# A change to a kernel

A Trainium2 kernel in Tile for eight cores. Each change is traced through the code before it is run; then its result is given, and at the end why.

## The inputs

From the reference program:

~~~python
D_MODEL = 1024
BATCH = 1
SEQ = 512
DEPTH = 2
N_A_LAYERS = DEPTH // 2
N_B_LAYERS = DEPTH - N_A_LAYERS
HEAD_DIM = 128
GDN_HEADS = 6
GDN_WIDTH = GDN_HEADS * HEAD_DIM
CONV_WIDTH = 4
CHUNK = 64
FOX_HEADS = 6
FOX_WIDTH = FOX_HEADS * HEAD_DIM
Q_BLOCK = 128
MEM_LEN = 256
MEM_HEADS = 4
MEM_HEAD_DIM = 64
MEM_WIDTH = MEM_HEADS * MEM_HEAD_DIM
MIX_WIDTH = GDN_WIDTH + MEM_WIDTH
A_IN_WIDTH = 4 * GDN_WIDTH + 2 * GDN_HEADS + MEM_WIDTH
B_IN_WIDTH = FOX_WIDTH + MEM_WIDTH
KV_WIDTH = 2 * FOX_WIDTH + FOX_HEADS
FFN_HIDDEN = 2816
EPS = 1e-6
NEG_INF = -1e30
kernel_name = "yoco_gdn_fox_macaron_memory"
~~~

The reference program's inputs, by name, type and shape, before any split over the cores:

~~~text
x: bfloat16 [1, 512, 1024]
mem: bfloat16 [1, 256, 1024]
ffn1_norm: bfloat16 [2, 1024]
ffn1_w_gate_up: bfloat16 [2, 1024, 5632]
ffn1_w_down: bfloat16 [2, 2816, 1024]
mix_norm: bfloat16 [2, 1024]
ffn2_norm: bfloat16 [2, 1024]
ffn2_w_gate_up: bfloat16 [2, 1024, 5632]
ffn2_w_down: bfloat16 [2, 2816, 1024]
gdn_w_in: bfloat16 [1, 1024, 3340]
gdn_conv: bfloat16 [1, 4, 2304]
gdn_A_log: bfloat16 [1, 6]
gdn_dt_bias: bfloat16 [1, 6]
gdn_out_norm: bfloat16 [1, 128]
fox_w_in: bfloat16 [1, 1024, 1024]
w_out: bfloat16 [2, 1024, 1024]
mem_norm: bfloat16 [1024]
mem_w_kv: bfloat16 [2, 1024, 512]
kv_norm: bfloat16 [1024]
kv_w: bfloat16 [1024, 1542]
kv_b_f: bfloat16 [6]
final_norm: bfloat16 [1024]
~~~

## The kernel

This version passes the check below. Parts that the changes do not touch are left out, as marked.

~~~python
import numpy as np
from concourse import mybir, bass
BF = mybir.dt.bfloat16
F16 = mybir.dt.float16
F32 = mybir.dt.float32
ALU = mybir.AluOpType
ACT = mybir.ActivationFunctionType
AX = mybir.AxisListType
EPS = 1e-6
SC = 64.0
ALLC = ("core_a", "core_b", "hbm")
G8 = [list(range(8))]
def input_shard_spec():
    return {
        "ffn1_w_down": (None, ALLC, None),
        "ffn2_w_down": (None, ALLC, None),
        "w_out": (None, None, ALLC),
    }
def _tables():
    i = np.arange(128)
    upper = (i[:, None] <= i[None, :]).astype(np.float32)
    mu = np.where(i[None, :] > i[:, None], 1e30, 0.0).astype(np.float32)
# ... lines 23 to 26 left out
    for l in range(7):
        same = (i[:, None] >> (l + 1)) == (i[None, :] >> (l + 1))
        m = same & (((i[:, None] >> l) & 1) == 1) & (((i[None, :] >> l) & 1) == 0)
        mats.append(m)
    c16 = np.concatenate([np.asarray(m, np.float32) for m in mats], axis=1)
    return c32, c16, cb
class Planned:
    def __init__(self, plan, name, eng):
        self._plan, self._name, self._eng = plan, name, eng
    def __getattr__(self, op):
        fn = getattr(self._eng, op)
        def call(*a, **k):
            out = a[0] if a else k["out"]
            n = 1
            for d in out.shape[1:]:
                n *= d
            if self._name == "PE":
                f32 = any(x is not None and x.dtype == F32 for x in (k.get("lhsT"), k.get("rhs")))
                c = max(n, 64) * (4 if f32 else 1) * 0.52
            elif self._name == "ACT":
                c = 130 + 0.85 * n
            elif self._name == "DVE":
                c = 70 + 0.75 * n
            else:
                c = 150 + n
            self._plan.op(self._name, c)
            return self._plan.anchor(self._name, fn(*a, **k))
        return call
class Plan:
    def __init__(self, nc):
        self.tensor = Planned(self, "PE", nc.tensor)
        self.vector = Planned(self, "DVE", nc.vector)
        self.scalar = Planned(self, "ACT", nc.scalar)
        self.gpsimd = Planned(self, "POOL", nc.gpsimd)
        self.sync = nc.sync
        self.clk = dict(PE=0.0, DVE=0.0, ACT=0.0, POOL=0.0)
        self.events = {}
        self.streams = []
        self.dep = self.pe_end = 0.0
        self.last = None
        self.arrival = self.last_pe = None
    def op(self, eng, cost):
        start = max(self.clk[eng], self.dep if self.last in (eng, None) else self.dep + 90)
        self.clk[eng] = end = start + cost
        if eng == "PE":
            self.pe_end = end
        self.dep = max(self.dep, end)
        self.last = eng
    def anchor(self, eng, ins):
        if self.arrival is not None and eng in self.arrival and self.last_pe is not None:
            self.arrival.discard(eng)
            self.tc.add_manual_dep(
                ins.ins,
                self.last_pe.name,
                mybir.DependencyInfo(mybir.DependencyClass.NoSync, mybir.DependencyReason.DATA),
                reason="arrival",
            )
        if eng == "PE":
            self.last_pe = ins.ins
        return ins
    def arrived(self, *engs):
        self.arrival = set(engs)
    def spawn(self, gen, prio, delay=0.0):
        self.streams.append([self.clk["PE"] + delay, prio, gen, None])
    def fire(self, name, delay=0.0):
        self.events[name] = self.dep + delay
    def run(self):
        while self.streams:
            now = self.clk["PE"]
            best = None
            for st in self.streams:
                if st[3] is not None:
                    if st[3] not in self.events:
                        continue
                    st[0], st[3] = max(st[0], self.events[st[3]]), None
                key = (max(st[0], now), st[1])
                if best is None or key < best[0]:
                    best = (key, st)
            st = best[1]
            if best[0][0] > now:
                self.clk["PE"] = best[0][0]
            self.dep = self.pe_end = st[0]
            self.last = None
            try:
                r = next(st[2])
            except StopIteration:
                self.streams.remove(st)
                continue
            if r is None:
                st[0] = self.pe_end
            elif isinstance(r, tuple):
                st[0] = max(self.pe_end, r[0])
            elif isinstance(r, str):
                st[3] = r
            else:
                st[0] = self.dep + 90 + r
class K:
    def __init__(self, tc, ins, outs):
        self.tc, self.nc, self.ins, self.out = tc, tc.nc, ins, outs[0]
    def run(self):
        tc, nc = self.tc, self.nc
        with tc.sbuf_pool(name="wts", bufs=1) as self.wp, tc.sbuf_pool(name="cst", bufs=1) as self.cp, tc.sbuf_pool(
            name="work", bufs=1
        ) as self.sp, tc.psum_pool(name="pmm", bufs=1) as self.pp:
            self.load()
            self.alloc_comm()
            self.real = nc
            self.nc = self.pl = Plan(nc)
            with tc.collective(
                replica_groups=G8,
                shared_outs=[b[:] for b in self.shared],
                sems=self.nsems,
            ) as cc:
                self.cc = cc
                self.semi = 0
                self.body()
    def sb(self, shape, dt, tag, bufs=1):
        return self.sp.tile(shape, dt, name=tag, tag=tag, bufs=bufs)
    def mm(self, shape=None, dt=F32, bufs=4):
        return self.pp.tile(shape or [128, 512], dt, name="mm", tag="mm", bufs=bufs)
    def sm(self, shape, dt=F32):
        return self.pp.tile(shape, dt, name="sm", tag="sm", bufs=4)
    def sem(self):
        s = self.cc.sems[self.semi]
        self.semi += 1
        return s
    def load(self):
# ... lines 154 to 162 left out
        T16 = nc.inline_tensor(t16.astype(np.float16), name="tab16")
        TB = nc.inline_tensor(tb.astype(ml_dtypes.bfloat16), name="tabb")
        self.x = cp.tile([128, 4, 1024], BF, name="x")
        xv = ins["x"][0].rearrange("(t p) f -> p t f", p=128)
        identb = cp.tile([128, 128], BF, name="identb")
        self.identb = identb
        a.dma_start(out=identb[:], in_=TB[:, 0:128])
        rows0 = cp.tile([8, 128], BF, name="rows0")
        self.rows0 = rows0
        a.dma_start(out=rows0[:], in_=ins["ffn1_norm"][0].rearrange("(k p) -> k p", p=128))
        for c in range(2):
            q.dma_start(out=self.x[:, c : c + 1, :], in_=xv[:, c : c + 1, :])
        self.wgu, self.wd = {}, {}
        self.later = []
        self.defer = False
        def put(out, src):
            if self.defer:
                self.later.append((out, src))
            else:
                q.dma_start(out=out, in_=src)
        def ffn(l, w, pieces):
            slot = "z" if (l, w) in ((0, 1), (1, 2)) else f"{w}{l}"
            gu = wp.tile([128, 8, 704], BF, name=f"wgu{slot}", tag=f"wgu{slot}")
            d = wp.tile([128, 3, 1024], BF, name=f"wd{slot}", tag=f"wd{slot}")
            src = ins[f"ffn{w}_w_gate_up"][l].rearrange("(k p) c -> p k c", p=128)
            n = 8 // pieces
            for i in range(pieces):
                ks = slice(i * n, (i + 1) * n)
                put(gu[:, ks, 0:352], src[:, ks, bass.ds(pid * 352, 352)])
                put(gu[:, ks, 352:704], src[:, ks, bass.ds(pid * 352 + 2816, 352)])
            if (l, w) == (0, 1):
                put(self.x[:, 2:4, :], xv[:, 2:4, :])
            sd = ins[f"ffn{w}_w_down"][l]
            put(d[:, 0:2, :], sd[0:256, :].rearrange("(m p) c -> p m c", p=128))
            put(d[0:96, 2, :], sd[256:352, :])
            self.wgu[(w, l)], self.wd[(w, l)] = gu, d
        ffn(0, 1, 4)
        c16 = cp.tile([128, 8, 128], F16, name="c16")
        put(c16[:], T16[:, :].rearrange("p (a b) -> p a b", a=8))
        self.ident = c16[:, 0, :]
        self.lmask = c16[:, 1:8, :]
        rows = cp.tile([49, 128], BF, name="rows")
        for jj, (nm, l) in enumerate((("ffn1_norm", 0), ("ffn1_norm", 1), ("mem_norm", None), ("kv_norm", None))):
            src = ins[nm] if l is None else ins[nm][l]
            put(rows[8 * jj : 8 * jj + 8, :], src.rearrange("(k p) -> k p", p=128))
        put(rows[32:34, :], ins["mix_norm"][:, bass.ds(pid * 128, 128)])
        put(rows[34:36, :], ins["ffn2_norm"][:, bass.ds(pid * 128, 128)])
# ... lines 210 to 216 left out
        xo = cp.tile([128, 4, 128], BF, name="xo")
        put(xo[:], xv[:, :, bass.ds(pid * 128, 128)])
        self.xo = xo
        c32 = cp.tile([128, 2, 128], F32, name="c32")
        put(c32[:], T32[:, :].rearrange("p (a b) -> p a b", a=2))
        self.U, self.MU = c32[:, 0, :], c32[:, 1, :]
        cmb = cp.tile([128, 2, 128], BF, name="cmb")
# ... lines 224 to 226 left out
        self.wgd = wp.tile([128, 8, 512], BF, name="wgd")
        for s in (1, 0, 2, 3):
            put(self.wgd[:, :, s * 128 : s * 128 + 128], gw[:, :, bass.ds(hd * 128 + 768 * s, 128)])
        self.wqab = wp.tile([128, 8, 66], BF, name="wqab")
# ... lines 231 to 233 left out
        self.scl = cp.tile([128, 3], BF, name="scl")
# ... lines 235 to 237 left out
        self.fgain = cp.tile([128, 128], BF, name="fgain")
        put(self.fgain[:], ins["final_norm"][bass.ds(pid * 128, 128)].partition_broadcast(128))
        self.defer = True
        self.mem = cp.tile([128, 2, 1024], BF, name="mem")
        put(self.mem[:], ins["mem"][0].rearrange("(t p) f -> p t f", p=128))
        self.wmk = wp.tile([128, 8, 128], BF, name="wmk")
        self.wmv = wp.tile([128, 8, 128], BF, name="wmv")
        for l in range(2):
            mw = ins["mem_w_kv"][l].rearrange("(k p) c -> p k c", p=128)
            put(self.wmk[:, :, l * 64 : l * 64 + 64], mw[:, :, bass.ds(mh * 64, 64)])
            put(self.wmv[:, :, l * 64 : l * 64 + 64], mw[:, :, bass.ds(mh * 64 + 256, 64)])
        self.wo, self.wom = {}, {}
        def wout(l):
            m = wp.tile([128, 6, 128], BF, name=f"wo{l}")
            e = wp.tile([64, 4, 128], BF, name=f"wom{l}")
            put(m[:], ins["w_out"][l, 0:768, :].rearrange("(k p) c -> p k c", p=128))
            put(e[:], ins["w_out"][l, 768:1024, :].rearrange("(k p) c -> p k c", p=64))
            self.wo[l], self.wom[l] = m, e
        self.early = len(self.later)
        wout(0)
        ffn(0, 2, 1)
        kw = ins["kv_w"].rearrange("(k p) c -> p k c", p=128)
        self.wkv = wp.tile([128, 8, 257], BF, name="wkv")
        put(self.wkv[:, :, 0:128], kw[:, :, bass.ds(hd * 128, 128)])
        put(self.wkv[:, :, 128:256], kw[:, :, bass.ds(hd * 128 + 768, 128)])
        put(self.wkv[:, :, 256:257], kw[:, :, bass.ds(hd + 1536, 1)])
        ffn(1, 1, 1)
        fw = ins["fox_w_in"][0].rearrange("(k p) c -> p k c", p=128)
        self.wfq = wp.tile([128, 8, 192], BF, name="wfq")
        put(self.wfq[:, :, 0:128], fw[:, :, bass.ds(hd * 128, 128)])
        put(self.wfq[:, :, 128:192], fw[:, :, bass.ds(mh * 64 + 768, 64)])
        wout(1)
        self.load_last = lambda: ffn(1, 2, 1)
    def alloc_comm(self):
        cp = self.cp
        self.a2a = [cp.tile([128, 8, 256], F16, name=f"a2a{t}") for t in range(2)]
        self.grs = [None, None]
        self.ag = [cp.tile([128, 8, 258], F16, name=f"ag{t}") for t in range(2)]
        self.agm = self.a2a
        self.agq = [cp.tile([64, 8, 256], F16, name=f"agq{t}") for t in range(2)]
        self.shared = [*self.a2a, *self.ag, *self.agq]
        self.nsems = 2 * (4 * 2 + 2 * 3)
    def gather(self, dst, src):
        s = self.sem()
        inc = self.cc.remote_dma_broadcast_einops(dst, src, remote_sem=s, repeat="R p f -> S p R f")
        self.cc.wait_inc(s, inc, acquire=[dst])
    def scatter(self, dst, src):
        s = self.sem()
        inc = self.cc.remote_dma_broadcast_einops(dst, src, remote_sem=s, rearrange="R p S f -> S p R f")
        self.cc.wait_inc(s, inc, acquire=[dst])
    def rsqrt(self, out, src, inv, eps, tag):
        nc = self.nc
        n = src.shape[-1]
        tmp = self.sb([128, n], F32, tag + "_t", 2)
        nc.vector.tensor_scalar(tmp[:], src, inv, eps, ALU.mult, ALU.add)
        nc.gpsimd.tensor_tensor(out, tmp[:], self.mhalf[:, 0:n], ALU.pow)
    def row_bcast(self, ps, col):
        for c in range(2):
            self.nc.tensor.matmul(
                ps[:, c, :], lhsT=col[:, c : c + 1].to_broadcast([128, 128]), rhs=self.ident, start=True, stop=True
            )
    def body(self):
        pl = self.pl
        pl.tc = self.tc
        self.consts0()
        pl.spawn(self.half(0), 0)
        pl.spawn(self.half(1), 1, 11500.0)
        pl.spawn(self.g_consts(), -2, 15000.0)
        pl.run()
    def g_loads(self, late):
        for out, src in self.later[self.early :] if late else self.later[: self.early]:
            n = 1
            for d in out.shape[1:]:
                n *= d
            rate = 330.0 if out.shape[-1] >= 256 else 170.0
            self.pl.arrived("POOL")
            self.nc.gpsimd.memset(out[(slice(0, 1),) * len(out.shape)], 0.0)
            self.nc.sync.dma_start(out=out, in_=src)
            yield out.shape[0] * n * 2 / rate + 200.0
    def g_consts(self):
        self.consts()
        yield
        self.own_h(0)
        yield (19000.0,)
        self.own_h(1)
        self.pl.spawn(self.g_memkv(), 1.5, 4000.0)
    def half(self, t):
        pl = self.pl
        yield from self.g_init(t)
        yield from self.g_ffn(t, 1, 0)
        if t == 0:
            pl.spawn(self.g_loads(False), -1, 2500.0)
        else:
            self.load_last()
        yield 2600
        yield from self.g_post(t, 32)
        if t == 1:
            pl.spawn(self.g_loads(True), -1)
        yield from self.g_gdn_proj(t)
        pl.spawn(self.g_memattn(t, 0, self.gd[0]), 3)
        yield from self.g_gdn_chain(t)
        yield 2400
        yield f"m0{t}"
        yield from self.g_wout(t, 0, 34)
        if t == 0:
            pl.spawn(self.g_fold(), 4)
        yield from self.g_ffn(t, 2, 0)
        yield 2600
        yield from self.g_post(t, None)
        yield "fold"
        yield from self.g_kv(t)
        yield from self.g_ffn(t, 1, 1)
        yield 2600
        yield from self.g_post(t, 33)
        yield from self.g_fox(t)
        yield 2400
        yield f"m1{t}"
        yield from self.g_wout(t, 1, 35)
        yield from self.g_ffn_last(t)
        yield 2600
        yield from self.g_final(t)
    def consts0(self):
        nc, cp = self.nc, self.cp
        self.mhalf = cp.tile([128, 4], F32, name="mhalf")
        nc.vector.memset(self.mhalf[:], -0.5)
        self.ones = cp.tile([128, 1], BF, name="ones")
        nc.vector.memset(self.ones[:], 1.0)
        ps = self.sm([128, 8], BF)
        nc.tensor.transpose(ps[:], self.rows0[:], self.identb[0:8, 0:8])
        self.gain0 = cp.tile([128, 8], F32, name="gain0")
        nc.vector.tensor_scalar(self.gain0[:], ps[:], 1.0 / SC, None, ALU.mult)
        self.h = cp.tile([128, 512], F32, name="h")
        self.u0 = [cp.tile([128, 8, 256], F16, name=f"u{t}") for t in range(2)]
        self.u = [u[:] for u in self.u0]
        self.rb, self.rs, self.pend = [None, None], [None, None], [None, None]
    def consts(self):
        nc, cp = self.nc, self.cp
        ps = self.sm([128, 49], BF)
        nc.tensor.transpose(ps[:], self.rows[:], self.identb[0:49, 0:49])
        self.gain = cp.tile([128, 49], F32, name="gain")
        nc.vector.tensor_copy(self.gain[:], ps[:])
        self.gsc = cp.tile([128, 4], F32, name="gsc")
        nc.vector.tensor_scalar(self.gsc[:], self.gain[:, 32:36], 1.0 / SC, None, ALU.mult)
        self.diag = cp.tile([128, 12, 128], F16, name="diag")
        for j in range(12):
            nc.vector.tensor_scalar(self.diag[:, j, :], self.ident, self.gain[:, 37 + j : 38 + j], None, ALU.mult)
        self.U16 = cp.tile([128, 128], F16, name="U16")
        nc.gpsimd.tensor_copy(self.U16[:], self.U)
        self.ghalf = cp.tile([128, 1], F32, name="ghalf")
        nc.vector.tensor_scalar(self.ghalf[:], self.gain[:, 36:37], 0.5, None, ALU.mult)
        self.xq = cp.tile([128, 3, 516], F16, name="xq")
        nc.vector.memset(self.xq[:, :, 0:3], 0.0)
        self.negA = cp.tile([128, 1], F32, name="negA")
        nc.scalar.activation(self.negA[:], self.scl[:, 0:1], ACT.Exp)
        nc.vector.tensor_scalar(self.negA[:], self.negA[:], -1.0, None, ALU.mult)
        self.scf = cp.tile([128, 2], F32, name="scf")
        nc.vector.tensor_copy(self.scf[:], self.scl[:, 1:3])
        self.fg = cp.tile([128, 128], F32, name="fg")
        nc.vector.tensor_scalar(self.fg[:], self.fgain[:], 1.0 / SC, None, ALU.mult)
# ... lines 397 to 409 left out
    def own_h(self, t):
        nc = self.nc
        ps = self.sm([128, 2, 128], BF)
        for c in range(2):
            nc.tensor.transpose(ps[:, c, :], self.xo[:, 2 * t + c, :], self.identb[:])
        nc.vector.tensor_copy(self.h[:, 256 * t : 256 * t + 256], ps[:].rearrange("p a b -> p (a b)"))
    def transpose_in(self, dst, xs, gain, ident, dt):
        nc = self.nc
        for kk in range(2):
# ... lines 419 to 423 left out
            for k in range(4):
                kg = 4 * kk + k
                gcol = gain[:, kg : kg + 1]
                if k % 2:
                    nc.scalar.activation(dst[:, kg, :], ps[:, k, :], ACT.Copy, scale=gcol)
                else:
                    nc.vector.tensor_scalar(dst[:, kg, :], ps[:, k, :], gcol, None, ALU.mult)
    def rstd(self, t, tot):
        nc = self.nc
        tmp = self.sb([128, 2], F32, "rn_t", 2)
        nc.vector.tensor_scalar(tmp[:], tot, 1.0 / (1024 * SC * SC), EPS / (SC * SC), ALU.mult, ALU.add)
        r16 = self.sb([128, 2], F16, f"rsb{t}", 2)
        nc.gpsimd.tensor_tensor(r16[:], tmp[:], self.mhalf[:, 0:2], ALU.pow)
        rs = self.sb([128, 2], F32, f"rsf{t}", 1)
        nc.gpsimd.tensor_tensor(rs[:], tmp[:], self.mhalf[:, 0:2], ALU.pow)
        self.rs[t] = rs
        self.pend[t] = r16
    def rbc(self, t):
        if self.pend[t] is None:
            return
        r16, self.pend[t] = self.pend[t], None
        nc = self.nc
        ps = self.sm([128, 2, 128])
        self.row_bcast(ps, r16)
        rb = self.sb([128, 256], F32, f"rb{t}", 1)
        nc.scalar.copy(rb[:], ps[:].rearrange("p a b -> p (a b)"))
        self.rb[t] = rb
    def g_memkv(self):
        nc, cp = self.nc, self.cp
        ss = self.sb([128, 2], F32, "ss", 2)
        for c in range(2):
            junk = self.sb([128, 1024], F16, "t1", 2)
            nc.scalar.activation(junk[:], self.mem[:, c, :], ACT.Square, accum_out=ss[:, c : c + 1])
        rs = self.sb([128, 2], F32, "rs", 2)
        self.rsqrt(rs[:], ss[:], 1.0 / 1024, EPS, "r0")
        xs = self.mem[:].bitcast(F16)
        yield 0
        for c in range(2):
            nc.vector.tensor_scalar(xs[:, c, :], self.mem[:, c, :], rs[:, c : c + 1], None, ALU.mult)
        mT = self.mT = cp.tile([128, 8, 256], F16, name="mT")
        self.transpose_in(mT, xs, self.gain[:, 16:24], self.ident, F16)
        yield
        ps = self.mm([128, 256])
        for k in range(8):
            nc.tensor.matmul(ps[:], lhsT=self.wmk[:, k, :], rhs=mT[:, k, :], start=k == 0, stop=k == 7)
        self.kmT = cp.tile([64, 2, 256], F16, name="kmT")
        nc.scalar.mul(self.kmT[:, 0, :], ps[0:64, :], 0.125)
        nc.scalar.mul(self.kmT[:, 1, :], ps[64:128, :], 0.125)
        yield
        ps = self.mm([128, 2, 128])
        for c in range(2):
            for k in range(8):
                nc.tensor.matmul(
                    ps[:, c, :], lhsT=mT[:, k, c * 128 : c * 128 + 128], rhs=self.wmv[:, k, :], start=k == 0, stop=k == 7
                )
        self.vm = cp.tile([128, 2, 128], F16, name="vm")
        nc.scalar.copy(self.vm[:], ps[:])
        self.pl.fire("mk")
        yield
    def norm_u(self, t):
        nc = self.nc
        ag = self.ag[t]
        ssv = ag[:].bitcast(BF)[:, :, 256:258].rearrange("p r c -> p c r")
        tot = self.sb([128, 2], F32, "tot", 2)
        nc.vector.tensor_reduce(tot[:], ssv, AX.X, ALU.add)
        self.rstd(t, tot[:])
        self.u[t] = ag[:, :, 0:256]
    def g_act(self, t, w, l):
# ... lines 492 to 496 left out
        def mms(ps, m, s, ks, first, last):
            M = 128 if m < 2 else 96
            o = s * 352 + m * 128
            for k in ks:
                nc.tensor.matmul(
                    ps[0:M, s, :],
                    lhsT=g[:, k, o : o + M],
                    rhs=u[:, k, :],
                    start=k == 0 and first,
                    stop=k == 7 and last,
                    skip_group_check=True,
                )
        def gate(ps, m):
            M = 128 if m < 2 else 96
            self.rbc(t)
            rb = self.rb[t]
            gt = self.sb([128, 256], F32, "gt", 2)
            nc.vector.tensor_tensor(gt[0:M, :], ps[0:M, 0, :], rb[0:M, :], ALU.mult)
            th = self.sb([128, 256], F32, "th", 2)
            nc.scalar.activation(th[0:M, :], gt[0:M, :], ACT.Tanh, scale=0.5)
            sg = self.sb([128, 256], F16, f"sg{t}", 2)
            nc.vector.scalar_tensor_tensor(sg[0:M, :], th[0:M, :], 1.0, gt[0:M, :], ALU.add, ALU.mult)
            return sg
        def up(ps, m, sg):
            M = 128 if m < 2 else 96
            nc.vector.tensor_tensor(act[0:M, m, :], sg[0:M, :], ps[0:M, 1, :], ALU.mult)
# ... lines 523 to 545 left out
    def g_ffn(self, t, w, l):
        nc = self.nc
        act = yield from self.g_act(t, w, l)
        d = self.wd[(w, l)]
        snd = self.x[:, 2 * t : 2 * t + 2, :].bitcast(F16).rearrange("p a (b c) -> p (a b) c", b=4)
        pss = [self.mm([128, 2, 256]) for _ in range(3)]
        def down(f2, m):
            M = 128 if m < 2 else 96
            for f in range(2):
                fo = (2 * f2 + f) * 128
                nc.tensor.matmul(
                    pss[f2][:, f, :],
                    lhsT=d[0:M, m, fo : fo + 128],
                    rhs=act[0:M, m, :],
                    start=m == 0 and f == 0,
                    stop=m == 2,
                    skip_group_check=True,
                )
        def evac(f2):
            if f2 == 1:
                nc.vector.tensor_copy(snd[:, 2 * f2 : 2 * f2 + 2, :], pss[f2][:])
            else:
                nc.scalar.copy(snd[:, 2 * f2 : 2 * f2 + 2, :], pss[f2][:])
        for m in range(2):
            for f2 in range(3):
                down(f2, m)
            yield
        for f2 in range(3):
            down(f2, 2)
            evac(f2)
        yield
        pss.append(self.mm([128, 2, 256]))
        for m in range(3):
            down(3, m)
        evac(3)
        self.scatter(self.a2a[t][:], snd)
    def reduce8(self, src, tag):
        nc = self.nc
        t1 = self.sb([128, 4, 256], F16, "t1", 2)
        nc.vector.tensor_tensor(t1[:], src[:, 0:4, :], src[:, 4:8, :], ALU.add)
        t2 = self.sb([128, 2, 256], F16, "th", 2)
        nc.vector.tensor_tensor(t2[:], t1[:, 0:2, :], t1[:, 2:4, :], ALU.add)
        t3 = self.sb([128, 256], F32, "t3", 2)
        nc.vector.tensor_tensor(t3[:], t2[:, 0, :], t2[:, 1, :], ALU.add)
        return t3
    def g_send(self, t, grow):
        nc = self.nc
        hs = self.h[:, 256 * t : 256 * t + 256]
        msg = self.sb([128, 258], F16, f"msg{t}", 1)
        sq = self.sb([128, 256], BF, f"sq{t}", 1)
        nc.scalar.activation(sq[:], hs, ACT.Square)
        yield 0
        if grow is None:
            nc.vector.tensor_scalar(msg[:, 0:256], hs, 1.0 / SC, None, ALU.mult)
        else:
            nc.vector.tensor_scalar(msg[:, 0:256], hs, self.gsc[:, grow - 32 : grow - 31], None, ALU.mult)
        ps = self.sm([128, 2])
        for c in range(2):
            nc.tensor.matmul(ps[:, c : c + 1], lhsT=sq[:, c * 128 : c * 128 + 128], rhs=self.ones[:], start=True, stop=True)
        nc.vector.tensor_copy(msg[:, 256:258].bitcast(BF), ps[:])
        self.gather(self.ag[t][:], msg[:])
        yield 2400
        self.pl.arrived("DVE", "PE")
        self.norm_u(t)
        yield
    def g_post(self, t, grow):
        nc = self.nc
        self.pl.arrived("DVE")
        t3 = self.reduce8(self.a2a[t], "f")
        rb = self.rb[t]
        nc.vector.scalar_tensor_tensor(t3[:], t3[:], 0.25, rb[:], ALU.mult, ALU.mult)
        hs = self.h[:, 256 * t : 256 * t + 256]
        nc.vector.tensor_tensor(hs, t3[:], hs, ALU.add)
        yield 0
        yield from self.g_send(t, grow)
    def g_softplus(self, out, x, tag):
        nc = self.nc
        n = x.shape[-1]
        def tl(k):
            return self.sb([128, n], F32, f"{tag}{k}", 2)
        V = nc.vector
# ... lines 627 to 632 left out
        for _ in range(2):
# ... lines 634 to 639 left out
            V.tensor_tensor(w[:], w[:], q[:], ALU.add)
        V.scalar_tensor_tensor(out, x, 0.0, w[:], ALU.max, ALU.add)
    def g_memattn(self, t, l, qm):
        nc = self.nc
# ... lines 644 to 653 left out
        nm = self.sb([128, 2], F32, f"nm{t}", 1)
        nc.vector.tensor_reduce(nm[:], lg[:], AX.X, ALU.max, negate=True)
        P = self.mem[:, t, 0:512].bitcast(F16).rearrange("p (a b) -> p a b", a=2)
        su = self.sb([128, 2], F32, f"msu{t}", 1)
# ... lines 658 to 669 left out
        PT = self.mem[:, t, 512:1024].bitcast(F16).rearrange("p (a b) -> p a b", a=2)
# ... lines 671 to 677 left out
        self.gather(self.agq[t][:], mo[:])
        self.pl.fire(f"m{l}{t}", 2400)
    def g_gdn_proj(self, t):
        nc = self.nc
# ... lines 682 to 711 left out
        S = small()
        yield
        o = 3 + 256 * t
        rbb = rb[:].unsqueeze(1).to_broadcast([128, 2, 256])
        for b in range(2):
            ps = self.mm([128, 2, 256])
# ... lines 718 to 742 left out
    def g_gdn_chain(self, t):
        nc = self.nc
        qm, be, gr, zs = self.gd
        def T(shape, dt, tag, bufs=1):
            return self.sb(shape, dt, f"{tag}{t}", bufs)
# ... lines 748 to 750 left out
        for c in range(2):
# ... lines 752 to 759 left out
            nc.scalar.activation(ty[:], y[:], ACT.Tanh, scale=0.5)
            ys.append((y, ty))
            yield
        grs = self.grs[t]
# ... lines 764 to 769 left out
        for dst, mask in ((gb, None), (g1, self.MUb), (g2, self.MLb)):
            for c in range(2):
                for x in range(2):
                    nc.tensor.matmul(
                        dst[:, c, :],
                        lhsT=grs[:, x, c : c + 1].to_broadcast([128, 128]),
                        rhs=self.U16[:],
                        start=x == 0,
                        stop=x == 1 and mask is None,
                    )
                if mask is not None:
                    nc.tensor.matmul(dst[:, c, :], lhsT=self.identb[:], rhs=mask, start=False, stop=True)
        for c in range(2):
            y, ty = ys[c]
            nc.vector.scalar_tensor_tensor(sy[:, c], ty[:], 1.0, y[:], ALU.add, ALU.mult)
            for s in range(2):
                j2 = self.sb([128, 128], BF, "junk2", 2)
                nc.scalar.activation(j2[:], sy[:, c, s, :], ACT.Square, accum_out=ssq[:, 2 * c + s : 2 * c + s + 1])
        yield
        gc = T([128, 2], F32, "gc")
        nc.vector.tensor_copy(gc[:], gcp[:])
        ngc = T([128, 2], F32, "ngc")
        nc.vector.tensor_scalar(ngc[:], gc[:], -1.0, None, ALU.mult)
        dec = T([128, 2], F32, "dec")
        nc.vector.tensor_tensor(dec[:], gb[:, :, 127], gc[:], ALU.subtract)
        yield
        rqk = T([128, 4], F32, "rqk")
        self.rsqrt(rqk[:], ssq[:], 1.0, 4 * EPS, "rk")
        E = T([128, 2, 128], F16, "E")
        ET = T([128, 2, 128], F16, "ET")
        egb = T([128, 2, 128], F32, "egb")
        beg = T([128, 2], F32, "beg")
        for c in range(2):
            nc.scalar.activation(E[:, c, :], g1[:, c, :], ACT.Exp, scale=-1.0, bias=gc[:, c : c + 1])
        nc.scalar.activation(egb[:], gb, ACT.Exp)
        for c in range(2):
            nc.scalar.activation(ET[:, c, :], g2[:, c, :], ACT.Exp, bias=ngc[:, c : c + 1])
        nc.scalar.activation(dec[:], dec[:], ACT.Exp)
        nc.scalar.activation(beg[:], gc[:], ACT.Exp)
        qk = T([128, 2, 2, 128], F16, "qk")
        for c in range(2):
            nc.vector.tensor_scalar(qk[:, c, 1, :], sy[:, c, 1, :], rqk[:, 2 * c + 1 : 2 * c + 2], None, ALU.mult)
        for c in range(2):
            nc.vector.tensor_scalar(qk[:, c, 0, :], sy[:, c, 0, :], rqk[:, 2 * c : 2 * c + 1], 128.0**-0.5, ALU.mult, ALU.mult)
        yield
        qkT = T([128, 2, 2, 128], F16, "qkT")
        pT = self.sm([128, 2, 2, 128], F16)
        for s in (1, 0):
            for c in range(2):
                nc.tensor.transpose(pT[:, s, c, :], qk[:, c, s, :], self.ident)
        nc.vector.tensor_copy(qkT[:, 1], pT[:, 1])
        nc.scalar.copy(qkT[:, 0], pT[:, 0])
        yield 0
        kb = T([128, 2, 128], F16, "kb")
        kt = T([128, 2, 128], F16, "kt")
        vb = T([128, 2, 128], F16, "vb")
        L = T([128, 2, 128], F16, "L")
        AT = T([128, 2, 128], F16, "AT")
        qhT = T([128, 2, 128], F16, "qhT")
        gk = self.sm([128, 2, 128])
        gq = self.sm([128, 2, 128])
        for c in range(2):
            nc.tensor.matmul(gk[:, c, :], lhsT=qkT[:, 1, c, :], rhs=qkT[:, 1, c, :], start=True, stop=True)
        for c in range(2):
            nc.vector.scalar_tensor_tensor(L[:, c, :], gk[:, c, :], be[:, c : c + 1], E[:, c, :], ALU.mult, ALU.mult)
        for c in range(2):
            nc.tensor.matmul(gq[:, c, :], lhsT=qkT[:, 1, c, :], rhs=qkT[:, 0, c, :], start=True, stop=True)
        def masked(l):
            Lm = T([128, 2, 128], F16, "Lm", 4)
            nc.gpsimd.tensor_tensor(Lm[:], L[:], self.lmask[:, l : l + 1, :].to_broadcast([128, 2, 128]), ALU.mult)
            return Lm
        def rest():
            nc.vector.tensor_tensor(AT[:], gq[:], ET[:], ALU.mult)
            yield
            nc.gpsimd.tensor_tensor(qhT[:], qkT[:, 0], egb[:], ALU.mult)
            yield
            nc.vector.tensor_tensor(beg[:], beg[:], be[:], ALU.mult)
            for c in range(2):
                nc.gpsimd.tensor_scalar(kb[:, c, :], qk[:, c, 1, :], beg[:, c : c + 1], None, ALU.mult)
            yield
            for c in range(2):
                nc.gpsimd.tensor_scalar(kt[:, c, :], qk[:, c, 1, :], dec[:, c : c + 1], None, ALU.mult)
            yield
            for c in range(2):
                nc.gpsimd.tensor_scalar(vb[:, c, :], sy[:, c, 2, :], be[:, c : c + 1], 0.5, ALU.mult, ALU.mult)
        Q = rest()
        Lm = masked(0)
        yield 0
        idb = self.ident.unsqueeze(1).to_broadcast([128, 2, 128])
        px = self.sm([128, 2, 128])
        for c in range(2):
            nc.tensor.matmul(px[:, c, :], lhsT=Lm[:, c, :], rhs=self.ident, start=True, stop=True)
        Ln = masked(1)
        X = T([128, 2, 128], F16, "X", 2)
        nc.vector.tensor_tensor(X[:], idb, px[:], ALU.subtract)
        Tt = T([128, 2, 128], F16, "Tt", 2)
        nc.vector.tensor_tensor(Tt[:], idb, Lm[:], ALU.subtract)
        yield 0
        for l in range(1, 7):
            Lm = Ln
            pP = self.sm([128, 2, 128])
            for c in range(2):
                nc.tensor.matmul(pP[:, c, :], lhsT=Lm[:, c, :], rhs=X[:, c, :], start=True, stop=True)
            P = T([128, 2, 128], F16, "P", 2)
            nc.scalar.mul(P[:], pP[:], -1.0)
# ... lines 875 to 877 left out
            for c in range(2):
                nc.tensor.matmul(px[:, c, :], lhsT=self.ident, rhs=X[:, c, :], start=True, stop=False)
                nc.tensor.matmul(px[:, c, :], lhsT=Tt[:, c, :], rhs=P[:, c, :], start=False, stop=True)
            X2 = T([128, 2, 128], F16, "X", 2)
            nc.vector.tensor_copy(X2[:], px[:])
            if l < 6:
                pt = self.sm([128, 2, 128])
                for c in range(2):
                    nc.tensor.matmul(pt[:, c, :], lhsT=self.ident, rhs=Tt[:, c, :], start=True, stop=False)
                    nc.tensor.matmul(pt[:, c, :], lhsT=P[:, c, :], rhs=Tt[:, c, :], start=False, stop=True)
                Ln = masked(l + 1)
                T2 = T([128, 2, 128], F16, "Tt", 2)
                nc.scalar.copy(T2[:], pt[:])
                Tt = T2
            X = X2
# ... lines 893 to 903 left out
        O = self.mm([128, 256])
        for c in range(2):
# ... lines 906 to 908 left out
            if n:
                nc.tensor.matmul(pv[:], lhsT=nw[:, c, :], rhs=self.Sb[:], start=False, stop=True)
            vn = T([128, 128], F16, "vn", 2)
            nc.scalar.copy(vn[:], pv[:])
            yield 0
            if n < 3:
# ... lines 915 to 917 left out
                S = self.sb([128, 128], F32, "S", 2)
                oldS, oldSb = (self.S, self.Sb) if n else (None, None)
                if n == 0:
                    nc.vector.tensor_copy(Sb[:], pS[:])
                    nc.vector.tensor_copy(S[:], pS[:])
                else:
                    egl = egb[:, c, 127:128]
                    nc.vector.scalar_tensor_tensor(Sb[:], self.S[:], egl, pS[:], ALU.mult, ALU.add)
                    nc.vector.scalar_tensor_tensor(S[:], self.S[:], egl, pS[:], ALU.mult, ALU.add)
            else:
                oldSb = self.Sb
            oc = O[:, c * 128 : c * 128 + 128]
            if n:
                nc.tensor.matmul(oc, lhsT=oldSb[:], rhs=qhT[:, c, :], start=True, stop=False)
            nc.tensor.matmul(oc, lhsT=vn[:], rhs=AT[:, c, :], start=n == 0, stop=True)
            if n < 3:
                self.Sb, self.S = Sb, S
            if n == 1:
                self.pl.fire("state")
            yield 0
        osq = T([128, 256], BF, "sq")
# ... lines 939 to 941 left out
        yield 0
        pss = self.sm([128, 2])
        for c in range(2):
            nc.tensor.matmul(pss[:, c : c + 1], lhsT=osq[:, c * 128 : c * 128 + 128], rhs=self.ones[:], start=True, stop=True)
        ro = T([128, 2], F16, "ro")
        self.rsqrt(ro[:], pss[:], 1.0 / 128, EPS, "ro_")
        yield 0
        pb = self.sm([128, 2, 128])
        self.row_bcast(pb, ro)
        om = self.sb([128, 256], F16, f"om{t}", 1)
        nc.vector.tensor_tensor(om[:], m1[:], pb[:].rearrange("p a b -> p (a b)"), ALU.mult)
        self.gather(self.agm[t][:], om[:])
    def g_wout(self, t, l, grow):
        nc = self.nc
        ps = self.mm([128, 256])
        self.pl.arrived("PE")
        for m in range(4):
            nc.tensor.matmul(ps[:], lhsT=self.wom[l][:, m, :], rhs=self.agq[t][:, m, :], start=m == 0, stop=False)
        for k in range(6):
            nc.tensor.matmul(ps[:], lhsT=self.wo[l][:, k, :], rhs=self.agm[t][:, k, :], start=False, stop=k == 5)
        hs = self.h[:, 256 * t : 256 * t + 256]
        nc.vector.tensor_tensor(hs, hs, ps[:], ALU.add)
        if l == 1:
            self.hT_final(t)
        yield from self.g_send(t, grow)
    def g_fold(self):
        nc = self.nc
        for k in range(8):
            for w, c0 in ((self.wkv, 24), (self.wgu[(1, 1)], 8)):
                self.pl.arrived("ACT")
                nc.scalar.activation(
                    w[:].bitcast(F16)[:, k, :], w[:, k, :], ACT.Copy, scale=self.gain[:, c0 + k : c0 + k + 1]
                )
                yield 900
        self.pl.fire("fold")
    def g_kv(self, t):
        nc = self.nc
        if t == 0:
            fl = self.mT[:].rearrange("p a b -> p (a b)")
            self.kT = fl[:, 0:512]
            self.V = fl[:, 512:1024].rearrange("p (a b) -> p a b", a=4)
            self.ncb = fl[:, 1024:2048].bitcast(F32)
# ... lines 984 to 1006 left out
        nc.vector.tensor_tensor(self.kT[:, 256 * t : 256 * t + 256], pk[:], rb[:], ALU.mult)
        self.pl.spawn(self.g_forget(t, xf, sp), 2)
    def g_forget(self, t, xf, sp):
        nc = self.nc
# ... lines 1011 to 1015 left out
        for c in range(2):
            nc.tensor.matmul(pc[:, c, :], lhsT=sp[:, c : c + 1].to_broadcast([128, 128]), rhs=self.U, start=True, stop=True)
        if t:
            yield "ncb0"
        for c in range(2):
            b = 2 * t + c
            cols = slice(b * 128, b * 128 + 128)
            if b == 0:
                nc.vector.tensor_copy(self.ncb[:, cols], pc[:, c, :])
            else:
                nc.vector.tensor_scalar(self.ncb[:, cols], pc[:, c, :], self.ncb[:, b * 128 - 1 : b * 128], None, ALU.add)
            nc.vector.tensor_tensor(self.cbm[:, cols], self.ncb[:, cols], self.MU, ALU.subtract)
        self.pl.fire(f"ncb{t}")
        yield
    def g_fox(self, t):
# ... lines 1031 to 1050 left out
        yield
        self.pl.spawn(self.g_memattn(t, 1, qm), 2)
        po = self.sm([128, 256])
        st = []
        for c in range(2):
            b = 2 * t + c
# ... lines 1057 to 1064 left out
            nm = self.sb([128, 1], F32, f"fnm{t}", 2)
            nc.vector.tensor_reduce(nm[:], lg[:, 0:nk], AX.X, ALU.max, negate=True)
            P = self.sb([128, 512], F16, f"{('qk', 'qkT')[c]}{t}", 1)
            su = self.sb([128, 1], F32, f"fsu{t}", 2)
            nc.scalar.activation(P[:, 0:nk], lg[:, 0:nk], ACT.Exp, bias=nm[:], accum_out=su[:])
            st.append((P, su))
            yield 0 if c else None
        for c in range(2):
            b = 2 * t + c
            nk = (b + 1) * 128
            P, su = st[c]
            rc = self.sb([128, 1], F32, f"frc{t}", 2)
            nc.vector.reciprocal(rc[:], su[:])
            nc.vector.tensor_scalar(P[:, 0:nk], P[:, 0:nk], rc[:], None, ALU.mult)
        PTs = []
        for c in range(2):
            b = 2 * t + c
            nk = (b + 1) * 128
            P = st[c][0]
# ... lines 1084 to 1086 left out
            PT = self.sb([128, 512], F16, f"{('egb', 'sy')[c]}{t}", 1)
            if c:
                nc.vector.tensor_copy(PT[:, 0:nk], pt[:, 0:nk])
            else:
                nc.scalar.copy(PT[:, 0:nk], pt[:, 0:nk])
            PTs.append(PT)
            yield 0 if c else None
        for c in range(2):
            b = 2 * t + c
# ... lines 1096 to 1102 left out
    def hT_final(self, t):
        nc = self.nc
        if t == 0:
            self.idf = self.cp.tile([128, 128], F32, name="idf")
            nc.vector.tensor_copy(self.idf[:], self.ident)
            self.hT = self.u0[0][:].rearrange("p a b -> p (a b)")[:, 0:1024].bitcast(F32).rearrange("p (a b) -> p a b", a=4)
        ps = self.sm([128, 2, 128])
        for c in range(2):
            b = 2 * t + c
            nc.tensor.transpose(ps[:, c, :], self.h[:, b * 128 : b * 128 + 128], self.idf[:])
        nc.vector.tensor_copy(self.hT[:, 2 * t : 2 * t + 2, :], ps[:])
    def g_ffn_last(self, t):
        nc = self.nc
        act = yield from self.g_act(t, 2, 1)
        d = self.wd[(2, 1)]
        snd = self.x[:, 2 * t : 2 * t + 2, :].bitcast(F16).rearrange("p a (b c f) -> p (a b) c f", b=4, c=2)
        pss = [self.mm([128, 4, 128]) for _ in range(3)]
        def down(i, m):
            c, fh = divmod(i, 2)
            M = 128 if m < 2 else 96
            nc.tensor.matmul(
                pss[i][:].rearrange("p a b -> p (a b)"),
                lhsT=act[0:M, m, c * 128 : c * 128 + 128],
                rhs=d[0:M, m, fh * 512 : fh * 512 + 512],
                start=m == 0,
                stop=m == 2,
            )
        def evac(i):
            c, fh = divmod(i, 2)
            o = snd[:, 4 * fh : 4 * fh + 4, c, :]
            if i == 1:
                nc.vector.tensor_copy(o, pss[i][:])
            else:
                nc.scalar.copy(o, pss[i][:])
        for m in range(2):
            for i in range(3):
                down(i, m)
            yield
        for i in range(3):
            down(i, 2)
            evac(i)
        yield
        pss.append(self.mm([128, 4, 128]))
        for m in range(3):
            down(3, m)
        evac(3)
        self.scatter(self.a2a[t][:], snd.rearrange("p s c f -> p s (c f)"))
    def g_final(self, t):
        nc = self.nc
        self.pl.arrived("DVE")
        t3 = self.reduce8(self.a2a[t], "l")
        rq = self.sb([128, 2], F32, "rq", 2)
        nc.vector.tensor_scalar(rq[:], self.rs[t][:], 0.25, None, ALU.mult)
        hf = self.sb([128, 2, 128], F32, f"zs{t}", 1)
        for c in range(2):
            nc.vector.scalar_tensor_tensor(
                hf[:, c, :], t3[:, c * 128 : c * 128 + 128], rq[:, c : c + 1], self.hT[:, 2 * t + c, :], ALU.mult, ALU.add
            )
        msg = self.sb([128, 258], F16, f"msg{t}", 1)
        ss = self.sb([128, 2], F32, "fss", 2)
        for c in range(2):
            j = self.sb([128, 128], BF, "junk2", 2)
            nc.scalar.activation(j[:], hf[:, c, :], ACT.Square, accum_out=ss[:, c : c + 1])
        nc.vector.tensor_tensor(
            msg[:, 0:256].rearrange("p (a b) -> p a b", a=2),
            hf[:],
            self.fg[:].unsqueeze(1).to_broadcast([128, 2, 128]),
            ALU.mult,
        )
        nc.vector.tensor_copy(msg[:, 256:258].bitcast(BF), ss[:])
        self.gather(self.ag[t][:], msg[:])
        yield 2400
        ag = self.ag[t]
        ssv = ag[:].bitcast(BF)[:, :, 256:258].rearrange("p r c -> p c r")
        tot = self.sb([128, 2], F32, "tot", 2)
        nc.vector.tensor_reduce(tot[:], ssv, AX.X, ALU.add)
        rs = self.sb([128, 2], F32, "rsl", 2)
        self.rsqrt(rs[:], tot[:], 1.0 / (1024 * SC * SC), EPS / (SC * SC), "rn")
        for c in range(2):
            o = self.sb([128, 8, 128], BF, "t1", 2)
            nc.vector.tensor_scalar(o[:], ag[:, :, c * 128 : c * 128 + 128], rs[:, c : c + 1], None, ALU.mult)
            b = 2 * t + c
            nc.sync.dma_start(
                out=self.out[0, b * 128 : b * 128 + 128, :], in_=o[:].rearrange("p r f -> p (r f)")
            )
def kernel(tc, ins, outs):
    K(tc, ins, outs).run()
~~~

## The check

Each version is built for the chip and then run in the instruction-level simulator with its race detector on. The run must end, and the outputs must be finite and agree with the reference within bounds. A version can fail by a data race, a semaphore race, a deadlock, NaN or inf, wrong values, a read of memory that it has not written, or a refusal by the build. The simulator fills memory that was never written with NaN and refuses most reads of bytes that still belong to an earlier tile. Tile gives a tile its slot at its first write; tiles of one tag take their slots in the order in which the code first writes them, while other ready work may be reordered; a deadlock over slots is found when the kernel is built.

## Change 1, to the kernel above

~~~diff
--- before.py
+++ after.py
@@ -66,7 +66,10 @@
         self.last = None
         self.arrival = self.last_pe = None
     def op(self, eng, cost):
-        start = max(self.clk[eng], self.dep if self.last in (eng, None) else self.dep + 90)
+        if eng == "PE":
+            start = self.clk[eng]
+        else:
+            start = max(self.clk[eng], self.dep if self.last in (eng, None) else self.dep + 90)
         self.clk[eng] = end = start + cost
         if eng == "PE":
             self.pe_end = end
@@ -87,7 +90,7 @@
     def arrived(self, *engs):
         self.arrival = set(engs)
     def spawn(self, gen, prio, delay=0.0):
-        self.streams.append([self.clk["PE"] + delay, prio, gen, None])
+        self.streams.append([self.clk["PE"] + delay, prio, gen, None, 1])
     def fire(self, name, delay=0.0):
         self.events[name] = self.dep + delay
     def run(self):
@@ -99,7 +102,7 @@
                     if st[3] not in self.events:
                         continue
                     st[0], st[3] = max(st[0], self.events[st[3]]), None
-                key = (max(st[0], now), st[1])
+                key = (max(st[0], now), st[4], st[1])
                 if best is None or key < best[0]:
                     best = (key, st)
             st = best[1]
@@ -112,12 +115,15 @@
             except StopIteration:
                 self.streams.remove(st)
                 continue
+            st[4] = int(r is None or isinstance(r, tuple))
             if r is None:
                 st[0] = self.pe_end
             elif isinstance(r, tuple):
                 st[0] = max(self.pe_end, r[0])
             elif isinstance(r, str):
                 st[3] = r
+            elif r < 0:
+                st[0] = self.pe_end
             else:
                 st[0] = self.dep + 90 + r
 class K:
@@ -174,10 +180,10 @@
             q.dma_start(out=self.x[:, c : c + 1, :], in_=xv[:, c : c + 1, :])
         self.wgu, self.wd = {}, {}
         self.later = []
-        self.defer = False
+        self.defer, self.what = False, "mem"
         def put(out, src):
             if self.defer:
-                self.later.append((out, src))
+                self.later.append((out, src, self.what))
             else:
                 q.dma_start(out=out, in_=src)
         def ffn(l, w, pieces):
@@ -254,19 +260,26 @@
             put(e[:], ins["w_out"][l, 768:1024, :].rearrange("(k p) c -> p k c", p=64))
             self.wo[l], self.wom[l] = m, e
         self.early = len(self.later)
+        self.what = "wout0"
         wout(0)
+        self.what = "f20"
         ffn(0, 2, 1)
+        self.what = "kv"
         kw = ins["kv_w"].rearrange("(k p) c -> p k c", p=128)
         self.wkv = wp.tile([128, 8, 257], BF, name="wkv")
         put(self.wkv[:, :, 0:128], kw[:, :, bass.ds(hd * 128, 128)])
         put(self.wkv[:, :, 128:256], kw[:, :, bass.ds(hd * 128 + 768, 128)])
         put(self.wkv[:, :, 256:257], kw[:, :, bass.ds(hd + 1536, 1)])
+        self.what = "f11"
         ffn(1, 1, 1)
+        self.what = "fq"
         fw = ins["fox_w_in"][0].rearrange("(k p) c -> p k c", p=128)
         self.wfq = wp.tile([128, 8, 192], BF, name="wfq")
         put(self.wfq[:, :, 0:128], fw[:, :, bass.ds(hd * 128, 128)])
         put(self.wfq[:, :, 128:192], fw[:, :, bass.ds(mh * 64 + 768, 64)])
+        self.what = "wout1"
         wout(1)
+        self.what = "f21"
         self.load_last = lambda: ffn(1, 2, 1)
     def alloc_comm(self):
         cp = self.cp
@@ -305,7 +318,9 @@
         pl.spawn(self.g_consts(), -2, 15000.0)
         pl.run()
     def g_loads(self, late):
-        for out, src in self.later[self.early :] if late else self.later[: self.early]:
+        todo = self.later[self.early :] if late else self.later[: self.early]
+        for n, (out, src, what) in enumerate(todo):
+            last = n + 1 == len(todo) or todo[n + 1][2] != what
             n = 1
             for d in out.shape[1:]:
                 n *= d
@@ -313,6 +328,8 @@
             self.pl.arrived("POOL")
             self.nc.gpsimd.memset(out[(slice(0, 1),) * len(out.shape)], 0.0)
             self.nc.sync.dma_start(out=out, in_=src)
+            if last:
+                self.pl.fire("ld_" + what)
             yield out.shape[0] * n * 2 / rate + 200.0
     def g_consts(self):
         self.consts()
@@ -341,6 +358,7 @@
         yield from self.g_wout(t, 0, 34)
         if t == 0:
             pl.spawn(self.g_fold(), 4)
+        yield "ld_f20"
         yield from self.g_ffn(t, 2, 0)
         yield 2600
         yield from self.g_post(t, None)
@@ -349,10 +367,12 @@
         yield from self.g_ffn(t, 1, 1)
         yield 2600
         yield from self.g_post(t, 33)
+        yield "ld_fq"
         yield from self.g_fox(t)
         yield 2400
         yield f"m1{t}"
         yield from self.g_wout(t, 1, 35)
+        yield "ld_f21"
         yield from self.g_ffn_last(t)
         yield 2600
         yield from self.g_final(t)
@@ -450,6 +470,7 @@
         self.rb[t] = rb
     def g_memkv(self):
         nc, cp = self.nc, self.cp
+        yield "ld_mem"
         ss = self.sb([128, 2], F32, "ss", 2)
         for c in range(2):
             junk = self.sb([128, 1024], F16, "t1", 2)
@@ -785,14 +806,14 @@
             for s in range(2):
                 j2 = self.sb([128, 128], BF, "junk2", 2)
                 nc.scalar.activation(j2[:], sy[:, c, s, :], ACT.Square, accum_out=ssq[:, 2 * c + s : 2 * c + s + 1])
-        yield
+        yield -1
         gc = T([128, 2], F32, "gc")
         nc.vector.tensor_copy(gc[:], gcp[:])
         ngc = T([128, 2], F32, "ngc")
         nc.vector.tensor_scalar(ngc[:], gc[:], -1.0, None, ALU.mult)
         dec = T([128, 2], F32, "dec")
         nc.vector.tensor_tensor(dec[:], gb[:, :, 127], gc[:], ALU.subtract)
-        yield
+        yield -1
         rqk = T([128, 4], F32, "rqk")
         self.rsqrt(rqk[:], ssq[:], 1.0, 4 * EPS, "rk")
         E = T([128, 2, 128], F16, "E")
@@ -811,7 +832,7 @@
             nc.vector.tensor_scalar(qk[:, c, 1, :], sy[:, c, 1, :], rqk[:, 2 * c + 1 : 2 * c + 2], None, ALU.mult)
         for c in range(2):
             nc.vector.tensor_scalar(qk[:, c, 0, :], sy[:, c, 0, :], rqk[:, 2 * c : 2 * c + 1], 128.0**-0.5, ALU.mult, ALU.mult)
-        yield
+        yield -1
         qkT = T([128, 2, 2, 128], F16, "qkT")
         pT = self.sm([128, 2, 2, 128], F16)
         for s in (1, 0):
@@ -836,20 +857,20 @@
             nc.tensor.matmul(gq[:, c, :], lhsT=qkT[:, 1, c, :], rhs=qkT[:, 0, c, :], start=True, stop=True)
         def masked(l):
             Lm = T([128, 2, 128], F16, "Lm", 4)
-            nc.gpsimd.tensor_tensor(Lm[:], L[:], self.lmask[:, l : l + 1, :].to_broadcast([128, 2, 128]), ALU.mult)
+            (nc.vector if l < 2 else nc.gpsimd).tensor_tensor(Lm[:], L[:], self.lmask[:, l : l + 1, :].to_broadcast([128, 2, 128]), ALU.mult)
             return Lm
         def rest():
             nc.vector.tensor_tensor(AT[:], gq[:], ET[:], ALU.mult)
-            yield
+            yield -1
             nc.gpsimd.tensor_tensor(qhT[:], qkT[:, 0], egb[:], ALU.mult)
-            yield
+            yield -1
             nc.vector.tensor_tensor(beg[:], beg[:], be[:], ALU.mult)
             for c in range(2):
                 nc.gpsimd.tensor_scalar(kb[:, c, :], qk[:, c, 1, :], beg[:, c : c + 1], None, ALU.mult)
-            yield
+            yield -1
             for c in range(2):
                 nc.gpsimd.tensor_scalar(kt[:, c, :], qk[:, c, 1, :], dec[:, c : c + 1], None, ALU.mult)
-            yield
+            yield -1
             for c in range(2):
                 nc.gpsimd.tensor_scalar(vb[:, c, :], sy[:, c, 2, :], be[:, c : c + 1], 0.5, ALU.mult, ALU.mult)
         Q = rest()
@@ -953,6 +974,7 @@
         self.gather(self.agm[t][:], om[:])
     def g_wout(self, t, l, grow):
         nc = self.nc
+        yield f"ld_wout{l}"
         ps = self.mm([128, 256])
         self.pl.arrived("PE")
         for m in range(4):
@@ -966,6 +988,8 @@
         yield from self.g_send(t, grow)
     def g_fold(self):
         nc = self.nc
+        yield "ld_kv"
+        yield "ld_f11"
         for k in range(8):
             for w, c0 in ((self.wkv, 24), (self.wgu[(1, 1)], 8)):
                 self.pl.arrived("ACT")
~~~

### Trace

1. Hunks in order.
   - `Plan.op`: PE's planned start becomes `self.clk[eng]`. Planning numbers only.
   - `spawn`, `run`: a stream record gains field 4, the sort key becomes `(max(st[0], now), st[4], st[1])`, and a negative yield sets `st[0]` to `pe_end`. This alters the order of emission.
   - `load`: `self.what` labels each deferred load.
   - `g_loads`: three-part records, and `ld_*` events fired after the last load of a label.
   - `half`, `g_memkv`, `g_wout`, `g_fold`: waits on those events.
   - `g_gdn_chain`: several `yield` become `yield -1`.
   - `masked`: levels 0 and 1 move from `nc.gpsimd` to `nc.vector`, tag `Lm{t}`, four slots.
   - No shape, pool tag or PSUM allocation changes.

2. Planner records. `spawn` builds five fields, so `st[4]` exists before the first comparison. Equal keys do not compare generators, because `key < best[0]` compares only numbers. For `r == -1`, the None, tuple and string branches miss, `elif r < 0` holds, and `st[4]` is 0. Loads yield positive floats and take the last branch. A string yield never reaches `r < 0`. No type error follows.

3. The reused `n` in `g_loads`. `for n, (out, src, what) in enumerate(todo)` computes `last` before `n = 1` overwrites it, and `enumerate` keeps its own count. Early list: `mem`, then two pairs for `wmk` and `wmv`, five records, all labelled `"mem"`. Trip 0 sees the same label next, so `last` is false; trip 2 likewise; trip 4 has `n + 1 == 5` and fires `ld_mem`. Late list: `wout0` has two records and fires on the second. `f20` has gate, up and two down records and fires on the fourth. `kv` has three, `f11` four, `fq` two, `wout1` two.

4. Is `f21` ever in the list? `self.what = "f21"` is the last label set, and `self.load_last()` runs in half 1 after `g_ffn(1, 1, 0)` with `defer` still true. `g_loads(True)` is spawned only after the following `g_post`, and its body slices `self.later` at its first `next`. Four `f21` records are therefore present, and the final one fires `ld_f21`.

5. Can the events wait in a ring, leaving `best` as None? `ld_mem` comes from the stream spawned by half 0 after its first FFN. `g_memkv` waits for it and fires `mk`. All late events come from the stream spawned by half 1 after its first `g_post`, a point reached without any printed event wait. Half 0 may stop at `ld_wout0`, but half 1 needs no later work of half 0 to reach the spawn. `g_fold` waits for `ld_kv` and `ld_f11`, whose producer never waits on an event. `g_fox` waits `ld_fq`, and `g_ffn_last` waits `ld_f21`. Events stay in the dictionary, so the second half finds them. No ring appears in the printed lines.

6. Does each weight read now follow its load in the code? `self.wmk` and `self.mem` are read after `ld_mem`; `self.wo[l]` and `self.wom[l]` after `ld_wout{l}`; `wgu[(2, 0)]` after `ld_f20`. `wkv` and `wgu[(1, 1)]` are read by the fold after both events and by the halves after `fold`. `wfq` follows `ld_fq`, and the last FFN follows `ld_f21`. The event fires after `nc.sync.dma_start` is emitted, not after data lands; Tile orders the actual RAW dependency from that emission order.

7. The reused slot `z`. Its second tiles are for `(1, 2)`, first written by the memset in `g_loads(True)`. Half 1 has emitted its FFN reads by then. Half 0 started 11500 ns earlier in the plan and uses the same tile in its first FFN. Its exact finishing time rests partly on omitted lines of `g_act`, but half 1's spawn also comes after its own whole FFN, a 2600 delay and `g_post`. No printed line lets half 1 overtake that far.

8. Can half 0 reach `g_post(0, 32)` before `consts` and `own_h(0)`? It reads `self.h` and `self.gsc`, with no event guarding them. `g_consts` starts at 15000 and, after `consts`, yields None, so its class becomes 1. Half 0 after `yield 2600` has class 0 and would win a tie despite priority -2. Half 0's printed PE work is 48 gate/up matmuls at 133 ns, 6390 ns, and 24 down matmuls, 3195 ns, plus input transposes. Adding evacuation and 2690 ns gives about 14 µs if the stream never waited for input. Dropping PE's wait on `dep` removes roughly 0.6 to 0.75 µs per stalled evacuation in the third `down` step. This is a real narrowing.

9. Correction to the total in step 8: it is a lower bound, since `g_init` and the scheduling part of `g_act` are left out. The `mms` signature takes partial `ks`, and `load` brings the first gate/up matrix in four pieces, but no printed line shows when the stream is resumed. The total therefore cannot be formed. This place stays a risk and not a finding. `own_h(1)` at 19000 has more room: half 1 begins at 11500, and 9.6 µs of printed PE work plus 2.69 µs puts its `g_post` past 23.7 µs. At its None yields in the FFN it has class 1 and priority 1, against -2 for `g_consts`.

10. PSUM slots under the new interleaving. `mm` and `sm` have four each. `pss` holds three `mm` tiles over yields; their release needs `down(f2, 2)` and `evac`, which write existing accumulators and need no new `mm` tile. `pss[3]` is first written after those evacuations. In the chain, `g1`, `g2` and `gb` are freed by exponentials that need no later `sm` tile. `gq` is freed by the `AT` product, which needs `ET`, not `px`. `pP` is freed by the ACT multiply before loop `px` needs `P`. `O` waits for `pv`, another tag, whose prior state comes from earlier chunks. Other ready work may pass a blocked first write.

11. Could an arrival edge close a slot ring? `anchor` adds an edge from the new instruction back to `last_pe`, already emitted. A ring would need `last_pe` blocked on a slot whose release needs the anchored instruction. `g_wout`'s anchored matmul opens its own tile, and the `g_post` vector read frees no PSUM. The PE mark left by `g_send` can fall on another stream's matmul, so the possibility is not excluded in every order, but no concrete blocked pair can be formed from the printed lines.

12. The DVE masks. `L`, `lmask` and `Lm` are fp16 in SBUF, all starting at partition 0, with `[128, 2, 128]` operands; `lmask` repeats through a stride-0 dimension, as `idb` does on DVE. The Trainium skill's hang condition needs two SBUF inputs in different quadrants, which is absent. `L` is written by DVE first; its skill page says DRAIN does not make same-engine RAW safe, and Tile supplies the dependency. Levels 2 to 6 remain on POOL, and four `Lm` slots cover the lookahead of one.

13. The `yield -1` values inside `rest` carry no data. How `Q` is advanced is left out. The products that it emits are unchanged, as are the collectives and `self.nsems`.

14. Weighing. No certain fault was found. The riskiest moved accesses are the late weight reads, closed by `self.pl.fire("ld_" + what)` after the DMA emission and the matching yields. The residual risks, in order, are `self.h` or `self.gsc` reached early and a slot ring through an arrival edge. The forecast is a pass, with moderate confidence.

Verdict before the run: it passes the check (chance of passing: 66 in 100).

### Result

The version passed the check.

## Why change 1 passed

A near version read memory that it had not written, or went out of bounds:

~~~text
concourse.bass_interp.WorkerFailure: Worker process crashed during simulation: 2 (exit code 1), 3 (exit code 1), 5 (exit code 1), 6 (exit code 1), 8 (exit code 1)
Worker 2 raised RuntimeError: Attempt to read data for sbuf tensor wmk_168 (id: 21) accessed memory that's partially uninitialized
(The other workers' errors are in this exception's `raised`, and on stderr.)
~~~

From that version to this one (the hunks that bear on the fault; 6 others are left out):

~~~diff
--- before.py
+++ after.py
@@ -181,8 +181,8 @@
         self.wgu, self.wd = {}, {}
         self.later = []
-        self.defer = False
+        self.defer, self.what = False, "mem"
         def put(out, src):
             if self.defer:
-                self.later.append((out, src))
+                self.later.append((out, src, self.what))
             else:
                 q.dma_start(out=out, in_=src)
@@ -312,5 +319,7 @@
         pl.run()
     def g_loads(self, late):
-        for out, src in self.later[self.early :] if late else self.later[: self.early]:
+        todo = self.later[self.early :] if late else self.later[: self.early]
+        for n, (out, src, what) in enumerate(todo):
+            last = n + 1 == len(todo) or todo[n + 1][2] != what
             n = 1
             for d in out.shape[1:]:
@@ -320,4 +329,6 @@
             self.nc.gpsimd.memset(out[(slice(0, 1),) * len(out.shape)], 0.0)
             self.nc.sync.dma_start(out=out, in_=src)
+            if last:
+                self.pl.fire("ld_" + what)
             yield out.shape[0] * n * 2 / rate + 200.0
     def g_consts(self):
@@ -457,4 +471,5 @@
     def g_memkv(self):
         nc, cp = self.nc, self.cp
+        yield "ld_mem"
         ss = self.sb([128, 2], F32, "ss", 2)
         for c in range(2):
~~~

The weakest place is the read of `self.wmk` in `g_memkv`. Rule: Tile takes a dependency from a tile's earlier accesses, in the order of emission, so a matmul emitted before a load does not wait for that load.

`g_loads` emits one deferred load per resumption, and `g_memkv` is a separate stream whose turn depends on planned times. Before this change only the delays and priorities kept them in order. The new planner start for PE shifts those times, and the class in the sort key now goes before the priority on a tie.

In the passing version `yield "ld_mem"` stops `g_memkv` before its first instruction. `self.pl.fire("ld_" + what)` runs only when `last` holds, which for `"mem"` is the fifth of five records. Both halves of `wmk` are then emitted ahead of the matmuls, and Tile orders the data itself.

The near version lacks the event and the wait. Its message names `wmk_168` as "partially uninitialized". That fits a `lhsT=self.wmk[:, k, :]` matmul emitted after some write of `wmk` but before its second `put`; that matmul is the only reader of `wmk` in the printed lines, and the message does not say which bytes were missing.

On a chip. No chip run of this version is shown, and a pass in the simulator leaves that open.

The trace in hindsight. The forecast was right. Steps 3 and 6 decided it: the early list has five records, all `"mem"`, and `wmk` is read after `ld_mem`. Step 14 put the main risk on the "late weight reads", while the near version broke on the early group; its closing line, the `fire` after the DMA, covers both. 

Steps 8 and 9 left `self.h` and `self.gsc` open, and steps 10 and 11 the slot rings; the pass settles them for this build. Step 10's account of `g1`, `g2`, `gb` and the tag of `pv`, step 13's of `Q`, and part of step 7 rest on left-out lines.

To carry over. When a change moves a hand-written planner's timing, check each deferred load against its first reader for an explicit event fired after the last record of that load's group, since planned delays alone may no longer keep the load ahead.
